# A change to a kernel

A Trainium2 kernel in Tile for eight cores. Each change is traced through the code before it is run; then its result is given, and at the end why.

## The inputs

From the reference program:

~~~python
D_MODEL = 1024
BATCH = 1
SEQ = 512
DEPTH = 2
DEC_BATCH = 1
DEC_SEQ = 512
PAST_LEN = 128
N_MIXERS = 2
N_A_LAYERS = (DEPTH + 1) // 2
N_B_LAYERS = DEPTH // 2
HEAD_DIM = 64
DILATION_PAIRS = ((128, 1), (512, 4), (2048, 16))
N_GROUPS_A = len(DILATION_PAIRS)
HEADS_PER_GROUP = 4
N_HEADS_A = N_GROUPS_A * HEADS_PER_GROUP
ATTN_WIDTH = N_HEADS_A * HEAD_DIM
CHUNK = 128
GATE_WIDTH = D_MODEL
N_SPATIAL_GROUPS = 8
SPATIAL_GROUP_WIDTH = GATE_WIDTH // N_SPATIAL_GROUPS
D_FF = 2816
CONV_WIDTH = 3
EPS = 1e-6
NEG_INF = -1e30
kernel_name = 'hybrid_dilated_attn_chunk_gmlp_encoder'
_drawn_inputs = setup_float32
def setup_float32(seed: int = 0) -> dict:
    key = jax.random.key(0)
    ks = jax.random.split(key, 18)
    f32 = jnp.float32
    def nrm(k, shape, scale):
        return jax.random.normal(k, shape, f32) * scale
    def gain(k, shape):
        return 1.0 + 0.02 * jax.random.normal(k, shape, f32)
    return {
        'x_prompt': nrm(ks[0], (BATCH, SEQ, D_MODEL), 1.0),
        'x_sample': nrm(ks[1], (DEC_BATCH, DEC_SEQ, D_MODEL), 1.0),
        'attn_norm_g': gain(ks[2], (N_A_LAYERS, D_MODEL)),
        'attn_w_qkv': nrm(ks[3], (N_A_LAYERS, D_MODEL, 3 * ATTN_WIDTH), D_MODEL ** -0.5),
        'attn_q_norm_g': gain(ks[4], (N_A_LAYERS, HEAD_DIM)),
        'attn_k_norm_g': gain(ks[5], (N_A_LAYERS, HEAD_DIM)),
        'attn_w_o': nrm(ks[6], (N_A_LAYERS, ATTN_WIDTH, D_MODEL), ATTN_WIDTH ** -0.5),
        'gmlp_norm_g': gain(ks[7], (N_B_LAYERS, D_MODEL)),
        'gmlp_w_in': nrm(ks[8], (N_B_LAYERS, D_MODEL, 2 * GATE_WIDTH), D_MODEL ** -0.5),
        'gmlp_v_norm_g': gain(ks[9], (N_B_LAYERS, GATE_WIDTH)),
        'gmlp_w_spatial': nrm(ks[10], (N_B_LAYERS, N_SPATIAL_GROUPS, CHUNK, CHUNK), CHUNK ** -0.5),
        'gmlp_b_spatial': gain(ks[11], (N_B_LAYERS, N_SPATIAL_GROUPS, CHUNK)),
        'gmlp_w_out': nrm(ks[12], (N_B_LAYERS, GATE_WIDTH, D_MODEL), GATE_WIDTH ** -0.5),
        'ffn_norm_g': gain(ks[13], (DEPTH, D_MODEL)),
        'ffn_w_up': nrm(ks[14], (DEPTH, D_MODEL, 2 * D_FF), D_MODEL ** -0.5),
        'ffn_conv_w': nrm(ks[15], (DEPTH, CONV_WIDTH, 2 * D_FF), CONV_WIDTH ** -0.5),
        'ffn_conv_b': nrm(ks[16], (DEPTH, 2 * D_FF), 0.02),
        'ffn_w_down': nrm(ks[17], (DEPTH, D_FF, D_MODEL), D_FF ** -0.5),
    }
def setup_float32(seed=0):
    import zlib
    import numpy as np
    out = dict(_drawn_inputs(seed))
    spreads = {}
    factors = {'attn_norm_g': 8.0,
     'attn_q_norm_g': 8.0,
     'attn_k_norm_g': 8.0,
     'gmlp_norm_g': 3.43,
     'gmlp_v_norm_g': 24.827,
     'gmlp_b_spatial': 24.855,
     'ffn_conv_b': 11.968,
     'ffn_norm_g': 8.0}
    for name, (base, spread) in spreads.items():
        noise = np.random.default_rng([zlib.crc32(name.encode()), seed]).standard_normal(out[name].shape)
        drawn = base * np.exp(spread * noise) if base else spread * noise
        out[name] = __import__('jax').numpy.asarray(drawn.astype(out[name].dtype))
    for name, factor in factors.items():
        out[name] = (out[name] * factor).astype(out[name].dtype)
    return out
def setup_inputs():
    return {k: jnp.asarray(v).astype(jnp.bfloat16) for k, v in setup_float32(0).items()}
~~~

## The kernel

This version passes the check below. Parts that the changes do not touch are left out, as marked.

~~~python
import ml_dtypes
import numpy as np
from concourse import bass, mybir
from concourse.kernels.custom_comms.operand import DstId, remote_transfer
from concourse.libnrt import (
    TRN2_NUM_CORES_PER_NODE as NODE,
    PhysicalAddress,
    get_dma_mask_from_physical,
    logical_to_physical_core_id,
)
BF = mybir.dt.bfloat16
F32 = mybir.dt.float32
F16 = mybir.dt.float16
OP = mybir.AluOpType
AF = mybir.ActivationFunctionType
ENG = mybir.EngineType
AX = mybir.AxisListType
EPS = 1e-6
PHYS = [[logical_to_physical_core_id(lg, nid, trn_type="TRN2") for lg in range(NODE)] for nid in range(2)]
def input_shard_spec():
    return {"ffn_w_down": (None, "hbm", None)}
def _tables():
# ... lines 23 to 33 left out
    for i in range(4):
        for g in range(3):
            sl[i, :, g] = slopes[g * 4 + i]
    ident = np.eye(128, dtype=np.float32)
    cst = np.concatenate([ident, nd], axis=1).astype(ml_dtypes.bfloat16)
    return cst, sl
def kernel(tc, ins, outs):
    nc = tc.nc
    PE, ACT, DVE, POOL, SP = nc.tensor, nc.scalar, nc.vector, nc.gpsimd, nc.sync
    cst_np, sl_np = _tables()
    cst_d = nc.inline_tensor(cst_np, name="cst_tab")
    sl_d = nc.inline_tensor(sl_np, name="slope_tab")
    pid = SP.partition_id()
    hh = pid & 1
    head = pid & 3
    pid_g = POOL.partition_id()
    bq_g = (pid_g >> 1) & 1
    from contextlib import ExitStack
    with ExitStack() as es:
        sb = es.enter_context(tc.sbuf_pool(name="sb", bufs=1))
        psx = es.enter_context(ExitStack())
        ps_ = [psx.enter_context(tc.psum_pool(name="ps", bufs=1))]
        p1n = [3]
        def T(shape, dt=BF, name=None, bufs=None, pool=None, tag=None):
            kw = {}
            if bufs is not None:
                kw["bufs"] = bufs
            if tag is not None:
                kw["tag"] = tag
            return (pool or sb).tile(list(shape), dt, name=name, **kw)
        def P1(shape, dt=F32, name="p1"):
            return ps_[0].tile(list(shape), dt, name=name, tag="b1", bufs=p1n[0])
        def warm(n):
            pt = ps_[0].tile([128, 4, 128], F32, name="pwm", tag="wm", bufs=1)
            for _ in range(n):
                PE.matmul(pt[:], ones32[:], ones32[:].unsqueeze(1).to_broadcast([128, 4, 128]), start=True, stop=True)
        def P2(shape, dt=F32, name="p2"):
            return ps_[0].tile(list(shape), dt, name=name, tag="b2", bufs=2)
# ... lines 72 to 79 left out
        cst = T([128, 10 * 128], name="cst")
        ident = cst[:, 0:128]
        nd = cst[:, 128:]
        ident16 = T([128, 128], F16, name="ident16")
        ones32 = T([128, 128], name="ones32")
        ones1 = T([128, 1], name="ones1")
        mhalf = T([128, 24], F32, name="mhalf")
        wsT = T([128, 4, 128], name="wsT")
        gv = T([128, 512], name="gv")
        gcol = T([128, 4, 8], F32, name="gcol")
        qkcol = T([128, 2], F32, name="qkcol")
        bscol = T([128, 4], F32, name="bscol")
# ... lines 92 to 94 left out
        NS = 24
        cc = es.enter_context(
            tc.collective(
                replica_groups=[list(range(8))],
# ... lines 99 to 104 left out
        def arms(engines=(ENG.Pool,)):
            for arm in tc.SwitchCoreId(list(engines), n=2 * NODE):
                phys = PHYS[arm.node_id_4 & 1]
                lg = arm.logical
                yield arm, lg % 8, lg - lg % 8, phys
        def xfer(arm, phys, base, dst_rank, src, dst, sem, engines=None):
            pd = phys[base + dst_rank]
            pa = PhysicalAddress.from_phys(pd)
            m = get_dma_mask_from_physical(arm.pa.phys, pd)
            if engines is not None:
                m &= engines
            return remote_transfer(
# ... lines 117 to 119 left out
                src=src,
                dst=dst,
            )
        def send_pair(dst, src):
            sem = free_sems.pop(0)
            for arm, r, base, phys in arms():
                cc.remote_dma_fused([xfer(arm, phys, base, r ^ 1, src, dst, sem)])
            return sem
        order = tc.manual_schedule(engines={ENG.PE, ENG.Activation, ENG.DVE, ENG.Pool, ENG.SP})
        es.enter_context(order)
        ap_ = ExitStack()
        at = ap_.enter_context(tc.sbuf_pool(name="at", bufs=1))
        lp = [at]
        xn = T([128, 4, 1024], name="xn", pool=at)
        wqk = T([128, 8, 6, 64], name="wqk", pool=at)
        wvr = T([128, 8, 3, 64], name="wvr", pool=at)
        wgq = T([128, 8, 384], F16, name="wgq", pool=at)
        wgv = T([128, 8, 192], F16, name="wgv", pool=at)
        wo = T([128, 2, 3, 1024], name="wo", pool=at)
        xT = T([128, 8, 512], name="xT", pool=at)
        xown = T([128, 8, 256], name="xown", pool=at)
        grow = T([8, 4, 128], name="grow", pool=at)
        qkrow = T([2, 64], name="qkrow", pool=at)
        ACT.dma_start(out=cst[:, 0:128], in_=cst_d[:, 0:128])
        def load_x(bs):
            with tc.If(pid < 4) as cnd:
                for b in bs:
                    SP.dma_start(out=xn[:, b], in_=ins["x_prompt"][0].rearrange("(p b) d -> p b d", b=4)[:, b])
            with cnd.Else():
                for b in bs:
                    SP.dma_start(out=xn[:, b], in_=ins["x_sample"][0].rearrange("(p b) d -> p b d", b=4)[:, b])
        wq_v = ins["attn_w_qkv"][0].rearrange("(k p) (s i d) -> p k s i d", p=128, i=4, d=64)
        load_x((0, 1))
        slope = T([128, 3], F32, name="slope", pool=at)
        SP.dma_start(out=slope[:], in_=sl_d[bass.ds(head, 1)][0])
        for k in range(4):
            SP.dma_start(out=wqk[:, k], in_=wq_v[:, k, 0:6, bass.ds(head, 1), :])
        load_x((2,))
        ACT.dma_start(out=grow[:, 0], in_=ins["attn_norm_g"][0].rearrange("(k p) -> k p", p=128))
        for j, nm in enumerate(("attn_q_norm_g", "attn_k_norm_g")):
            ACT.dma_start(out=qkrow[j : j + 1, :], in_=ins[nm][0:1, :])
        ACT.dma_start(out=grow[:, 1], in_=ins["gmlp_norm_g"][0].rearrange("(k p) -> k p", p=128))
        ACT.dma_start(out=grow[:, 2:4], in_=ins["ffn_norm_g"].rearrange("l (k p) -> k l p", p=128))
        for k in range(4, 8):
            SP.dma_start(out=wqk[:, k], in_=wq_v[:, k, 0:6, bass.ds(head, 1), :])
        load_x((3,))
        for g in range(3):
            SP.dma_start(out=wvr[:, :, g], in_=wq_v[:, :, 6 + g, bass.ds(head, 1), :].rearrange("p k i d -> p k (i d)"))
        SP.dma_start(out=cst[:, 128:], in_=cst_d[:, 128:])
        bsrow = T([4, 128], name="bsrow", pool=at)
        SP.dma_start(out=bsrow[:], in_=ins["gmlp_b_spatial"][0][bass.ds(hh * 4, 4), :])
        crow = [T([11, 4, 2, 128], name=f"crow{l}", pool=at) for l in range(2)]
        for l in range(2):
            for t in range(3):
                cv = ins["ffn_conv_w"][l, t].rearrange("(s e m c) -> m s e c", s=2, e=2, m=11)
                SP.dma_start(out=crow[l][:, t], in_=cv[:, :, bass.ds(hh, 1), :])
            cv = ins["ffn_conv_b"][l].rearrange("(s e m c) -> m s e c", s=2, e=2, m=11)
            SP.dma_start(out=crow[l][:, 3], in_=cv[:, :, bass.ds(hh, 1), :])
        wo_v = ins["attn_w_o"][0].rearrange("(g j r) d -> r j g d", g=3, j=2)
        for j in range(2):
            for g in range(3):
                SP.dma_start(out=wo[:, j, g], in_=wo_v[:, j, g])
        GROUPS = [(0, 2), (2, 2), (4, 2), (6, 2), (8, 2), (10, 1)]
        def load_up_group(l, gi, gate=None):
            v = ins["ffn_w_up"][l].rearrange("(k p) (s f) -> p k s f", p=128, s=2)
            m0, n = GROUPS[gi]
            pairt = []
            for s in range(2):
                w = T([128, 8, n * 128], name=f"wup{l}_{m0}_{s}", tag="wup", bufs=12)
                if gate is not None:
                    gate.memset(w[:, 0:8:4, 0:1], 0.0)
                for k0 in (0, 4):
                    SP.dma_start(out=w[:, k0 : k0 + 4], in_=v[:, k0 : k0 + 4, s, bass.ds(hh * 1408 + m0 * 128, n * 128)])
                pairt.append(w)
            return pairt
        wup0 = [load_up_group(0, 0), load_up_group(0, 1)]
        DVE.memset(ones32[:], 32.0)
        DVE.memset(ones1[:], 1.0)
        DVE.memset(mhalf[:], -0.5)
        for l in range(2):
            POOL.memset(halo[l][:], 0.0)
        dummy = T([128, 1], name="dummy")
        DVE.memset(dummy[:], 0.0)
        ACT.activation(dummy[:], dummy[:], AF.Exp)
        warm(12)
        ssx = T([128, 4], F32, name="ssx", pool=at)
        qn = [T([128, 6, 64], F16, name=f"qn{b}", pool=at) for b in range(4)]
        vn_ = [T([128, 192], name=f"v{b}", pool=at) for b in range(4)]
        qkT = T([64, 2, 3, 4, 128], F16, name="qkT", pool=at)
        s6s = [T([128, 6], F32, name=f"s6{b}", pool=at) for b in range(4)]
        pws = [T([128, 6], F32, name=f"pws{b}", pool=at) for b in range(4)]
        ee = T([128, 4], F32, name="ee", pool=at)
        vx = T([128, 4], F32, name="vx", pool=at)
        vpw = T([128, 4], F32, name="vpw", pool=at)
        xTv = xT[:].rearrange("p k (u b) -> p k b u", b=4)
        def x_transpose(b):
            for hf in range(2):
                pt = (P2 if hf or b == 3 else P1)([128, 4, 128], BF, name=f"pxT{b}{hf}")
                for k in range(4):
                    PE.transpose(pt[:, k], xn[:, b, (4 * hf + k) * 128 : (4 * hf + k + 1) * 128], ident)
                if hf == 0:
                    DVE.tensor_copy(xTv[:, 0:4, b], pt[:])
                else:
                    ACT.copy(xTv[:, 4:8, b], pt[:])
        def x_square(b):
            jk = xown[:, 4 * (b // 2) : 4 * (b // 2) + 4].rearrange("p a t -> p (a t)")
            ACT.activation(jk, xn[:, b], AF.Square, accum_out=ssx[:, b : b + 1])
        def col_transpose(dst, row, n):
            pt = P1([128, 8], BF, name="pcol")
            cols = row.shape[1]
            PE.transpose(pt[:cols, :n], row, ident[:n, :n])
            DVE.tensor_copy(dst, pt[:cols, :n])
        def gain_consts():
            pt = P1([128, 4, 8], BF, name="pcolg")
            for j in range(1, 4):
                PE.transpose(pt[:, j], grow[:, j], ident[:8, :8])
            DVE.tensor_copy(gcol[:, 1:4], pt[:, 1:4])
        pq = [None] * 4
        def qk_mm(bs, mid=None, mk=4):
            for b in bs:
                pq[b] = P1([128, 6, 64], name=f"pqk{b}") if b < 3 else ps_[0].tile([128, 6, 64], F32, name="pqk3", tag="wm", bufs=1)
            for k in range(8):
                for b in bs:
                    PE.matmul(pq[b][:].rearrange("p a d -> p (a d)"), xTv[:, k, b], wgq[:, k], start=(k == 0), stop=(k == 7))
                if k == mk and mid is not None:
                    mid()
        sqt_ = [None] * 4
        def qk_sq(b):
            sqt_[b] = T([128, 6, 64], F32, name=f"sqq{b}", pool=at, tag="sqq", bufs=2)
            ACT.activation(sqt_[b][:], pq[b][:], AF.Square)
        def qk_stat(b):
            DVE.tensor_scalar(ee[:, b : b + 1], ssx[:, b : b + 1], 64 * EPS / 1024, 64 * EPS * EPS, op0=OP.mult, op1=OP.add)
            DVE.tensor_reduce(s6s[b][:], sqt_[b][:], AX.X, OP.add)
            DVE.tensor_scalar(s6s[b][:], s6s[b][:], ee[:, b : b + 1], None, op0=OP.add)
        def qk_pow(b, t=None):
            c = slice(0, 6) if t is None else slice(3 * t, 3 * t + 3)
            POOL.tensor_tensor(pws[b][:, c], s6s[b][:, c], mhalf[:, c], op=OP.pow)
        qraw = [None] * 4
        qr_t = T([128, 4, 3, 64], F32, name="qr_t", tag="x13")
        def q_raw(b):
            qraw[b] = qr_t[:, b - 1]
            ACT.copy(qraw[b], pq[b][:, 0:3])
        def qk_norm(b, t=None):
            c = slice(0, 6) if t is None else slice(3 * t, 3 * t + 3)
            n = c.stop - c.start
            src = qraw[b] if t == 0 and qraw[b] is not None else pq[b][:, c]
            DVE.tensor_tensor(qn[b][:, c], src, pws[b][:, c].unsqueeze(2).to_broadcast([128, n, 64]), op=OP.mult)
        pvv = [None, None]
        def v_mm(b):
            if b % 2 == 0:
                pvv[b // 2] = P1([128, 2, 192], name=f"pvv{b}") if b == 0 else ps_[0].tile([128, 2, 192], F32, name="pvv2", tag="wm", bufs=1)
            for k in range(8):
                PE.matmul(pvv[b // 2][:, b % 2], xTv[:, k, b], wgv[:, k], start=(k == 0), stop=(k == 7))
        def qk_t(b, t):
            pt = (P1, P2)[t]([64, 3, 128], F16, name=f"pqkT{b}{t}")
            for a in range(3):
                PE.transpose(pt[:, a], qn[b][:, 3 * t + a], ident16[:])
            if t == 0 and b == 2:
                ACT.activation(qkT[:, 0, :, b], pt[:], AF.Copy, scale=qkcol[0:64, 0:1])
            elif t == 0:
                DVE.tensor_scalar(qkT[:, 0, :, b], pt[:], qkcol[0:64, 0:1], None, op0=OP.mult)
            else:
                ACT.copy(qkT[:, 1, :, b], pt[:])
        stage = [T([64, 2, 3, 128], name=f"stage{c}", pool=at) for c in range(2)]
        Pr, Zs, Dz, PTs, Ss = [None] * 4, [None] * 4, [None] * 4, [None] * 4, [None] * 4
        def s_parts(b):
            S = Ss[b]
            return [
                (S[:, 0:512], qkT[:, 0, 0, b], qkT[:, 1, 0].rearrange("p a c -> p (a c)"), nd[:, (3 - b) * 128 : (7 - b) * 128]),
                (S[:, 512:640], qkT[:, 0, 1, b], qkT[:, 1, 1, b], nd[:, 7 * 128 : 8 * 128]),
                (S[:, 640:768], qkT[:, 0, 2, b], qkT[:, 1, 2, b], nd[:, 8 * 128 : 9 * 128]),
            ]
        def bias(b):
            Ss[b] = P2([128, 768], name=f"S{b}")
            for g, (o, q, k, n) in enumerate(s_parts(b)):
                PE.matmul(o, dhi[:, g], n, start=(g < 2), stop=False)
        def scores(b):
            for g, (o, q, k, n) in enumerate(s_parts(b)):
                PE.matmul(o, q, k, start=False, stop=(g != 1))
        def smax(b):
            S = Ss[b]
            nm = T([128, 1], F32, name=f"nm{b}", pool=at)
            Zs[b] = T([128, 1], F32, name=f"zs{b}", pool=at)
            DVE.tensor_reduce(nm[:], S[:], AX.X, OP.max, negate=True)
            Pr[b] = T([128, 768], name=f"pr{b}", pool=at, tag="pr", bufs=2)
            ACT.activation(Pr[b][:], S[:], AF.Exp, bias=nm[:], scale=1.0, accum_out=Zs[b][:])
        def inv_z(b):
            rz = T([128, 1], F32, name=f"rz{b}", pool=at)
            DVE.reciprocal(rz[:], Zs[b][:])
            Dz[b] = T([128, 128], F16, name=f"dz{b}", pool=at, tag="dz", bufs=2)
            DVE.tensor_scalar(Dz[b][:], ident16[:], rz[:], 32.0, op0=OP.mult, op1=OP.mult)
        def ptr(b):
            pt = [P1([128, 3, 128], name=f"pPT{b}_{e}") for e in range(2)]
            PTs[b] = T([128, 6, 128], name=f"PT{b}", pool=at, tag="PT", bufs=2)
            for j in range(6):
                PE.matmul(pt[j // 3][:, j % 3], Pr[b][:, j * 128 : (j + 1) * 128], Dz[b][:], start=True, stop=True)
            ACT.copy(PTs[b][:, 0:3], pt[0][:])
            DVE.tensor_copy(PTs[b][:, 3:6], pt[1][:])
        def pv(b):
            po = P1([64, 3, 128], name=f"po{b}")
            for j in range(4):
                PE.matmul(po[:, 0], vn_[j][:, 0:64], PTs[b][:, j], start=(j == 0), stop=(j == 3))
            PE.matmul(po[:, 1], vn_[b][:, 64:128], PTs[b][:, 4], start=True, stop=True)
            PE.matmul(po[:, 2], vn_[b][:, 128:192], PTs[b][:, 5], start=True, stop=True)
            o = stage[b // 2][:].rearrange("d h g (u v) -> d v g h u", v=2)[:, b & 1]
            if b == 2:
                ACT.copy(o, po[:].rearrange("d g (h u) -> d g h u", h=2))
            else:
                DVE.tensor_copy(o, po[:].rearrange("d g (h u) -> d g h u", h=2))
        def send_o(c):
# ... lines 330 to 336 left out
                            arm, phys, base, (r & 4) + j,
                            stage[c][:, j >> 1],
                            oT[(i % 2) * 64 : (i % 2) * 64 + 64, i // 2, c],
                            sem,
                            engines=0x1111 << j,
                        )
                    )
                cc.remote_dma_fused(ts)
            return sem
        x_transpose(0)
        DVE.tensor_copy(ident16[:], ident)
        col_transpose(gcol[:, 0], grow[:, 0], 8)
        x_transpose(1)
        col_transpose(qkcol[0:64, :], qkrow[:], 2)
        DVE.tensor_scalar(qkcol[0:64, 0:1], qkcol[0:64, 0:1], qkcol[0:64, 1:2], 8.0, op0=OP.mult, op1=OP.mult)
        gain_consts()
        x_square(0)
        x_square(1)
        x_square(2)
        def wgq_scale(k0, k1):
            for k in range(k0, k1):
                DVE.tensor_scalar(wgq[:, k], wqk[:, k].rearrange("p a d -> p (a d)"), gcol[:, 0, k : k + 1], None, op0=OP.mult)
        def wgv_scale(k0, k1, eng=DVE):
            for k in range(k0, k1):
                eng.tensor_scalar(wgv[:, k], wvr[:, k].rearrange("p a d -> p (a d)"), gcol[:, 0, k : k + 1], None, op0=OP.mult)
        dhi = T([128, 3, 128], F16, name="dhi", pool=at)
        for g in range(3):
            POOL.tensor_scalar(dhi[:, g], ident, slope[:, g : g + 1], None, op0=OP.mult)
        wgq_scale(0, 8)
        qk_mm((0, 1), lambda: x_transpose(2))
        qk_sq(0)
        qk_sq(1)
        qk_stat(0)
        qk_pow(0)
        qk_mm((2,), lambda: x_transpose(3), 1)
        qk_stat(1)
        qk_pow(1, 1)
        wgv_scale(0, 8)
        qk_sq(2)
        x_square(3)
        qk_stat(2)
        qk_pow(2, 1)
        qk_norm(0)
        qk_mm((3,))
        qk_sq(3)
        qk_stat(3)
        qk_pow(3, 1)
        q_raw(1)
        q_raw(2)
        qk_t(0, 1)
        qk_norm(1, 1)
        v_mm(0)
        DVE.tensor_scalar(vx[:], ssx[:], 1024 * EPS, None, op0=OP.add)
        qk_pow(1, 0)
        POOL.tensor_tensor(vpw[:], vx[:], mhalf[:, 0:4], op=OP.pow)
        qk_norm(2, 1)
        qk_t(0, 0)
        qk_t(1, 1)
        qk_t(2, 1)
        qk_norm(3, 1)
        qk_t(3, 1)
        q_raw(3)
        bias(0)
        qk_pow(2, 0)
        qk_pow(3, 0)
        for h in range(2):
            for q in range(2):
                POOL.tensor_copy(xown[:, 4 * q : 4 * q + 4, h * 128 : h * 128 + 128], xT[:, 4 * q : 4 * q + 4, bass.ds(bq_g * 256 + h * 128, 128)])
        pw_ = {}
        x1T = T([128, 8, 256], name="x1T", tag="x13")
        xo_v = xown[:].rearrange("p k (u c v) -> p k c u v", c=2, v=2)
        def w_o(c, dh, pool=None):
            pt = P1([128, 4, 128], name=f"pwo{c}{dh}")
            pw_[c, dh] = pt
            for e in range(4):
                d = 4 * dh + e
                for j in range(2):
                    for g in range(3):
                        PE.matmul(
                            pt[:, e], wo[:, j, g, d * 128 : (d + 1) * 128], oT[:, j, c, g],
                            start=(j == 0 and g == 0), stop=False,
                        )
                PE.matmul(pt[:, e].rearrange("p (u v) -> p u v", v=2), ident, xo_v[:, d, c], start=False, stop=True)
        def cat(t, c):
            return t.rearrange("p (u c v) -> p c u v", c=2, v=2)[:, c]
        def x1_out(c, dh, F):
            pt = pw_[c, dh]
            xg = F.xg
            if dh == 1:
                x1c = xn[:, 2 + c, 0:512].rearrange("p (k t) -> p k t", k=4)
            sq = F.sq_half(c, dh)
            ds_ = slice(4 * dh, 4 * dh + 4)
            o = x1T[:, ds_].rearrange("p d (u c v) -> p c d u v", c=2, v=2)[:, c]
            if dh == 0:
                src = pt
                ACT.activation(sq, pt[:], AF.Square)
            else:
                src = x1c
                DVE.tensor_copy(x1c, pt[:])
                DVE.tensor_tensor(sq, x1c, x1c, op=OP.mult)
            for e in range(4):
                d = 4 * dh + e
                i = src[:, e].rearrange("p (u v) -> p u v", v=2)
                dst = cat(xg[:, d, 1:257], c)
                if dh == 0:
                    ACT.activation(dst, i, AF.Copy, scale=gcol[:, 2, d : d + 1])
                else:
                    DVE.tensor_scalar(dst, i, gcol[:, 2, d : d + 1], None, op0=OP.mult)
            if dh == 0:
                ACT.copy(o, pt[:].rearrange("p d (u v) -> p d u v", v=2))
            else:
                POOL.tensor_copy(o, x1c.rearrange("p d (u v) -> p d u v", v=2))
        NR = 4
        class Ffn:
            def __init__(self, l, xg, hT, gT, X, wup):
                self.l, self.xg, self.hT, self.gT, self.X, self.wup = l, xg, hT, gT, X, wup
                self.raw, self.yr, self.sqt, self.pn = {}, {}, [None, None], None
            def w_of(self, m, s):
                gi = m // 2
                return self.wup[gi][s], m - GROUPS[gi][0]
            def raw_mm(self, m, cols, new):
                for s in range(2):
                    if new:
                        self.raw[m, s] = P1([128, 256], name=f"pr{self.l}_{m}_{s}")
                    w, mi = self.w_of(m, s)
                    for k in range(8):
                        PE.matmul(
                            cols(self.raw[m, s][:]), w[:, k, mi * 128 : (mi + 1) * 128], cols(self.xg[:, k, 1:257]),
                            start=(k == 0), stop=(k == 7),
                        )
            def raw_save(self, m):
                for s in range(2):
                    y = T([128, 258], name=f"yr{self.l}_{m}_{s}", pool=lp[0], tag=f"yr{m}{s}", bufs=1)
                    POOL.memset(y[:, 0:258:257], 0.0)
                    ACT.copy(y[:, 1:257], self.raw[m, s][:])
                    self.yr[m, s] = y
            def sq_half(self, c, dh):
                if dh == 0:
                    self.sqt[c] = xn[:, c].rearrange("p (k t) -> p k t", k=8)
                return self.sqt[c][:, 4 * dh : 4 * dh + 4]
            def sq(self, c):
                X = self.X[:, :, c * 128 : (c + 1) * 128]
                self.sqt[c] = T([128, 8, 128], name=f"sqf{self.l}{c}", pool=lp[0], tag=f"sq{c}", bufs=1)
                DVE.tensor_tensor(self.sqt[c][:], X, X, op=OP.mult)
            def pss(self, c):
                if self.pn is None:
                    self.pn = P1([128, 2], name=f"pn{self.l}")
                for k in range(8):
                    PE.matmul(self.pn[:, c : c + 1], self.sqt[c][:, k], ones1[:], start=(k == 0), stop=(k == 7))
            def rstd(self):
                l = self.l
                sse = T([128, 2], F32, name=f"sse{l}", pool=lp[0])
                DVE.tensor_scalar(sse[:], self.pn[:], 1024 * EPS, None, op0=OP.add)
                pw = T([128, 2], F32, name=f"pwf{l}", pool=lp[0])
                POOL.tensor_tensor(pw[:], sse[:], mhalf[:, 0:2], op=OP.pow)
                self.dg = T([128, 2, 128], name=f"dgf{l}", pool=lp[0])
                for c in range(2):
                    DVE.tensor_scalar(self.dg[:, c], ident, pw[:, c : c + 1], None, op0=OP.mult)
# ... lines 495 to 514 left out
            def scale_raw(self, m):
                for s in range(2):
                    y = self.yr[m, s]
                    DVE.tensor_tensor(y[:, 1:257], y[:, 1:257], Rt[self.l][:], op=OP.mult)
            def halo_in(self):
                cc.wait_inc(self.sem, 16, acquire=[halo[self.l][:]])
            def h_scale(self):
                l = self.l
                for q in range(2):
                    ks = slice(4 * q, 4 * q + 4)
                    DVE.tensor_tensor(
                        self.hT[:, ks, 1:257], self.xg[:, ks, 1:257],
                        Rt[l][:].unsqueeze(1).to_broadcast([128, 4, 256]), op=OP.mult,
                    )
            def h_edge(self):
                DVE.tensor_copy(self.hT[:, :, 0:258:257].rearrange("p k s -> p s k"), halo[self.l][:])
# ... lines 531 to 542 left out
            def conv_raw(self, m):
                self.conv(m, [self.yr[m, s][:] for s in range(2)], True)
            def edge_fix(self, m):
                acc = self.racc[m]
                for s in range(2):
                    DVE.tensor_tensor(acc[s][:, 0:256:255], acc[s][:, 0:256:255], self.yh[:, :, m, s], op=OP.add)
            def full(self, m):
                pts = []
                for s in range(2):
                    pt = P1([128, 258], name=f"pu{self.l}_{m}_{s}")
                    pts.append(pt[:])
                    w, mi = self.w_of(m, s)
                    for k in range(8):
                        PE.matmul(pt[:], w[:, k, mi * 128 : (mi + 1) * 128], self.hT[:, k], start=(k == 0), stop=(k == 7))
                self.conv(m, pts)
            racc = {}
            def conv(self, m, pts, raw=False):
                l = self.l
                cw = lambda t, s: ccol[l][:, t, s, m : m + 1]
# ... lines 562 to 587 left out
            def silu(self):
                if self.pend is None:
                    return
                m, acc = self.pend
                self.pend = None
                sg = T([128, 256], name=f"sg_{self.l}_{m}", pool=lp[0], tag="sg", bufs=2)
                ACT.activation(sg[:], acc[0][:], AF.Silu)
                (DVE if m == 10 else POOL).tensor_tensor(self.gT[:, m], sg[:], acc[1][:], op=OP.mult)
            def run(self, cb, gate, between=None):
                full = lambda t: t
                self.raw_mm(0, cb, False)
                self.raw_save(0)
                self.pss(1)
                self.rstd()
                self.raw_mm(1, cb, False)
                self.raw_save(1)
                self.bcast(gate)
                self.scale_raw(0)
                self.h_scale()
                self.raw_mm(2, full, True)
                self.conv_raw(0)
                self.scale_raw(1)
                self.raw_save(2)
                self.raw_mm(3, full, True)
                self.halo_in()
                self.h_edge()
# ... lines 614 to 629 left out
                for m in range(5, 11):
                    self.full(m)
                    if m == 6 and between is not None:
                        between()
                self.silu()
            def silu_raw(self, m):
                pend, self.pend = self.pend, (m, self.racc[m])
                self.silu()
                self.pend = pend
        def partial_out(psum, dh, xprev, rcv, snd, t, c):
            ds_ = slice(4 * dh, 4 * dh + 4)
            ACT.copy(snd[:, ds_], psum[:])
            DVE.tensor_tensor(t[:, ds_], psum[:], xprev[:, ds_, c * 128 : (c + 1) * 128], op=OP.add)
            return send_pair(rcv[:, ds_], snd[:, ds_])
        h0T = T([128, 8, 258], name="h0T", tag="hT")
        xg0 = T([128, 8, 258], name="xg0", tag="xg")
        gT0 = T([128, 11, 256], name="gT0", tag="gT")
        F0 = Ffn(0, xg0, h0T, gT0, x1T, wup0)
        def v_out(c):
            for b in (2 * c, 2 * c + 1):
                ACT.activation(vn_[b][:], pvv[c][:, b % 2], AF.Copy, scale=vpw[:, b : b + 1])
        def conv_consts():
            pt = P1([128, 2, 8, 16], BF, name="pcc")
            for l in range(2):
                for t in range(4):
                    for s in range(2):
                        PE.transpose(pt[:, l, t * 2 + s, 0:11], crow[l][:, t, s], ident[:11, :11])
            for l in range(2):
                DVE.tensor_copy(ccol[l][:].rearrange("p t s m -> p (t s) m"), pt[:, l, :, 0:11])
        qk_norm(1, 0)
        scores(0)
        smax(0)
        qk_t(1, 0)
        v_mm(1)
        bias(1)
        v_out(0)
        scores(1)
        qk_norm(2, 0)
        smax(1)
        v_mm(2)
        qk_t(2, 0)
        inv_z(0)
        qk_norm(3, 0)
        inv_z(1)
        qk_t(3, 0)
        ptr(0)
        bias(2)
        scores(2)
        smax(2)
        v_mm(3)
        v_out(1)
        ptr(1)
        bias(3)
        scores(3)
        inv_z(2)
        smax(3)
        warm(1)
        pv(0)
        pv(1)
        semA = send_o(0)
        inv_z(3)
        ptr(2)
        warm(1)
        ptr(3)
        pv(2)
        warm(1)
        pv(3)
        semB = send_o(1)
        ACT.activation(dummy[:], dummy[:], AF.Silu)
        cc.wait_inc(semA, 16, acquire=[oT[:, :, 0]])
        w_o(0, 0)
        x1_out(0, 0, F0)
        w_o(0, 1)
        x1_out(0, 1, F0)
        psx.close()
        ps_[0] = es.enter_context(tc.psum_pool(name="ps8", bufs=1, reuse_waits="tile"))
        p1n[0] = 7
        ca = lambda t: cat(t, 0)
        cb = lambda t: cat(t, 1)
        cc.wait_inc(semB, 16, acquire=[oT[:, :, 1]])
        w_o(1, 0)
        x1_out(1, 0, F0)
        w_o(1, 1)
        x1_out(1, 1, F0)
        F0.pss(0)
        F0.raw_mm(0, ca, True)
        conv_consts()
        col_transpose(bscol[:], bsrow[:], 4)
        F0.raw_mm(1, ca, True)
        wup0.append(load_up_group(0, 2, DVE))
        ap_.close()
        lp[0] = es.enter_context(tc.sbuf_pool(name="late", bufs=1, reuse_waits="tile"))
        win = T([128, 8, 2, 512], name="win", pool=lp[0])
        wout = T([128, 4, 1024], name="wout", pool=lp[0])
# ... lines 724 to 726 left out
        def gate0():
            SP.dma_start(out=wsn[:], in_=ins["gmlp_w_spatial"][0].rearrange("g p q -> p g q")[:, bass.ds(hh * 4, 4), :])
            SP.dma_start(out=gvr[:], in_=ins["gmlp_v_norm_g"][0:1, bass.ds(hh * 512, 512)].to_broadcast([128, 512]))
            for gi in range(3, 6):
                wup0.append(load_up_group(0, gi, DVE if gi == 3 else None))
            dv = ins["ffn_w_down"][0].rearrange("(m p) d -> p m d", p=128)
            for m in range(0, 11, 2):
                SP.dma_start(out=wdn0[:, m : min(11, m + 2)], in_=dv[:, m : min(11, m + 2)])
            win_v = ins["gmlp_w_in"][0].rearrange("(k p) (s f) -> p k s f", p=128, s=2)
            for s in (1, 0):
                for k0 in range(0, 8, 2):
                    SP.dma_start(out=win[:, k0 : k0 + 2, s], in_=win_v[:, k0 : k0 + 2, s, bass.ds(hh * 512, 512)])
        def spatial_consts():
            pt = P1([128, 4, 128], BF, name="pws")
            for g in range(4):
                PE.transpose(pt[:, g], wsn[:, g], ident)
            DVE.tensor_copy(wsT[:], pt[:])
            DVE.tensor_scalar(gv[:], gvr[:], 32.0, None, op0=OP.mult)
        F0.run(cb, gate0, spatial_consts)
        ACT.activation(dummy[:], dummy[:], AF.Gelu_apprx_tanh)
        tt = [T([128, 8, 128], name=f"tt{c}", pool=lp[0]) for c in range(2)]
        snd = [T([128, 8, 128], name=f"snd{c}", pool=lp[0]) for c in range(2)]
# ... lines 749 to 755 left out
        def resid_in(c, t, rcv, sems_, Xn, xg, gidx):
            for q in range(2):
                ks = slice(4 * q, 4 * q + 4)
                cc.wait_inc(sems_[q], 16, acquire=[rcv[:, ks]])
                DVE.tensor_tensor(Xn[:, ks, c * 128 : (c + 1) * 128], t[:, ks], rcv[:, ks], op=OP.add)
                for k in range(4 * q, 4 * q + 4):
                    src = Xn[:, k, c * 128 : (c + 1) * 128]
                    if k % 2 == 0:
                        ACT.activation(xg[:, k], src, AF.Copy, scale=gcol[:, gidx, k : k + 1])
                    else:
                        DVE.tensor_scalar(xg[:, k], src, gcol[:, gidx, k : k + 1], None, op0=OP.mult)
        def g_in(c):
            resid_in(c, tt[c], rcv0[c], sem0[c], x2T, xgm[c], 1)
            sqg[c] = T([128, 8, 128], name=f"sqg{c}", pool=lp[0], tag=f"sq{c}", bufs=1)
            X = x2T[:, :, c * 128 : (c + 1) * 128]
            DVE.tensor_tensor(sqg[c][:], X, X, op=OP.mult)
# ... lines 772 to 806 left out
        def g_u(c):
            pu_ = P1([128, 512], name=f"pgu{c}")
            for k in range(8):
                PE.matmul(pu_[:], xgm[c][:, k], win[:, k, 0], start=(k == 0), stop=(k == 7))
            ACT.activation(ut[c][:], pu_[:], AF.Gelu_apprx_tanh, scale=scg[c][:])
        def v_stat(c):
            DVE.tensor_tensor_reduce(vg[c][:], vt[c][:], vt[c][:], 1.0, 0.0, OP.mult, OP.add, ssv[c][:])
            sem = send_pair(rcvv[c][:], ssv[c][:])
            DVE.tensor_tensor(vg[c][:], vt[c][:], gv[:], op=OP.mult)
            return sem
        def v_norm(c, sem):
            cc.wait_inc(sem, 16, acquire=[rcvv[c][:]])
            st = T([128, 1], F32, name=f"st{c}", pool=lp[0])
            DVE.tensor_scalar(st[:], ssv[c][:], rcvv[c][:], 1024 * EPS, op0=OP.add, op1=OP.add)
            rv = T([128, 1], F32, name=f"rv{c}", pool=lp[0])
            POOL.tensor_tensor(rv[:], st[:], mhalf[:, 0:1], op=OP.pow)
            vq = vt[c]
            DVE.tensor_scalar(vq[:], vg[c][:], rv[:], None, op0=OP.mult)
            return vq
        def g_spatial(c, vq):
            pS = P1([128, 4, 128], name=f"pS{c}")
            y = T([128, 4, 128], name=f"y{c}", pool=lp[0], tag="y", bufs=2)
            for g in range(4):
                PE.matmul(pS[:, g], wsT[:, g], vq[:, g * 128 : (g + 1) * 128], start=True, stop=True)
            for g in range(4):
                DVE.scalar_tensor_tensor(y[:, g], pS[:, g], bscol[:, g : g + 1], ut[c][:, g * 128 : (g + 1) * 128], op0=OP.add, op1=OP.mult)
            return y
        def g_yt(c, y):
            yT = T([128, 4, 128], name=f"yT{c}", pool=lp[0], tag="yT", bufs=2)
            for hf in range(2):
                pt = P1([128, 2, 128], BF, name=f"pyT{c}{hf}")
                for g in range(2):
                    PE.transpose(pt[:, g], y[:, 2 * hf + g], ident)
                o = yT[:, 2 * hf : 2 * hf + 2]
                if hf == 0:
                    ACT.copy(o, pt[:])
                else:
                    DVE.tensor_copy(o, pt[:])
            return yT
        semg = [[None, None], [None, None]]
        tg = [T([128, 8, 128], name=f"tg{c}", pool=lp[0]) for c in range(2)]
        def g_out(c, yT, dhs=(0, 1)):
            for dh in dhs:
                po = P1([128, 4, 128], name=f"pgo{c}{dh}")
                for d in range(4 * dh, 4 * dh + 4):
                    for g in range(4):
                        PE.matmul(po[:, d - 4 * dh], wout[:, g, d * 128 : (d + 1) * 128], yT[:, g], start=(g == 0), stop=(g == 3))
                semg[c][dh] = partial_out(po, dh, x2T, rcvg[c], snd[c], tg[c], c)
# ... lines 855 to 895 left out
        def gate1():
            wup1.append(load_up_group(1, 5, DVE))
            dv = ins["ffn_w_down"][1].rearrange("(m p) d -> p m d", p=128)
            for half, off in ((1, (1 - hh) * 512), (0, hh * 512)):
                for m0 in range(0, 11, 3):
                    m1 = min(11, m0 + 3)
                    SP.dma_start(out=wdn1[:, m0:m1, half * 512 : half * 512 + 512], in_=dv[:, m0:m1, bass.ds(off, 512)])
# ... lines 903 to 908 left out
        def other_half(c):
            cs = slice(c * 128, (c + 1) * 128)
            po = P1([128, 512], name=f"pfo{c}")
            for m in range(11):
                PE.matmul(po[:], gT1[:, m, cs], wdn1[:, m, 512:1024], start=(m == 0), stop=(m == 10))
            sf = snd[c][:, 0:4].rearrange("p d t -> p (d t)")
            ACT.copy(sf, po[:])
            semf[c] = send_pair(rcvf[c][:], sf)
# ... lines 917 to 932 left out
        def n_inc(phys, base):
            to = phys[base]
            return sum(bin(get_dma_mask_from_physical(phys[base + j], to)).count("1") for j in range(1, 8))
        def store(c, f0, f1, sem):
            for arm, r, base, phys in arms((ENG.Pool, ENG.SP)):
                if r == 0:
                    cc.wait_inc(sem, n_inc(phys, base), acquire=[finR[:, c, :, f0:f1]])
                    for a in range(2):
                        o = outs[a][0].rearrange("(b c p) (e f) -> c p b e f", b=2, c=2, e=2)[c][:, :, :, f0:f1]
                        i = finR[:, c, a * 4 : a * 4 + 4, f0:f1].rearrange("p (b e) f -> p b e f", b=2)
                        if f1 - f0 == 512:
                            SP.dma_start(out=o, in_=i)
                        else:
                            for e in range(2):
                                SP.dma_start(out=o[:, :, e], in_=i[:, :, e])
# ... lines 948 to 956 left out
~~~

## The check

Each version is built for the chip and then run in the instruction-level simulator with its race detector on. The run must end, and the outputs must be finite and agree with the reference within bounds. A version can fail by a data race, a semaphore race, a deadlock, NaN or inf, wrong values, a read of memory that it has not written, or a refusal by the build. The simulator fills memory that was never written with NaN and refuses most reads of bytes that still belong to an earlier tile. Tile gives a tile its slot at its first write; tiles of one tag take their slots in the order in which the code first writes them, while other ready work may be reordered; a deadlock over slots is found when the kernel is built.

## Change 1, to the kernel above

~~~diff
--- before.py
+++ after.py
@@ -47,13 +47,13 @@
     hh = pid & 1
     head = pid & 3
     pid_g = POOL.partition_id()
-    bq_g = (pid_g >> 1) & 1
+    bq = (pid >> 1) & 1
     from contextlib import ExitStack
     with ExitStack() as es:
         sb = es.enter_context(tc.sbuf_pool(name="sb", bufs=1))
         psx = es.enter_context(ExitStack())
         ps_ = [psx.enter_context(tc.psum_pool(name="ps", bufs=1))]
-        p1n = [3]
+        p1n = [2]
         def T(shape, dt=BF, name=None, bufs=None, pool=None, tag=None):
             kw = {}
             if bufs is not None:
@@ -133,14 +133,15 @@
         xn = T([128, 4, 1024], name="xn", pool=at)
         wqk = T([128, 8, 6, 64], name="wqk", pool=at)
         wvr = T([128, 8, 3, 64], name="wvr", pool=at)
-        wgq = T([128, 8, 384], F16, name="wgq", pool=at)
-        wgv = T([128, 8, 192], F16, name="wgv", pool=at)
         wo = T([128, 2, 3, 1024], name="wo", pool=at)
-        xT = T([128, 8, 512], name="xT", pool=at)
-        xown = T([128, 8, 256], name="xown", pool=at)
+        xT = T([128, 4, 8, 128], F16, name="xT", pool=at)
+        xo = T([128, 2, 1024], name="xo", pool=at)
         grow = T([8, 4, 128], name="grow", pool=at)
         qkrow = T([2, 64], name="qkrow", pool=at)
         ACT.dma_start(out=cst[:, 0:128], in_=cst_d[:, 0:128])
+        dummy = T([128, 1], name="dummy")
+        DVE.memset(dummy[:], 0.0)
+        ACT.activation(dummy[:], dummy[:], AF.Exp)
         def load_x(bs):
             with tc.If(pid < 4) as cnd:
                 for b in bs:
@@ -175,6 +176,14 @@
                 SP.dma_start(out=crow[l][:, t], in_=cv[:, :, bass.ds(hh, 1), :])
             cv = ins["ffn_conv_b"][l].rearrange("(s e m c) -> m s e c", s=2, e=2, m=11)
             SP.dma_start(out=crow[l][:, 3], in_=cv[:, :, bass.ds(hh, 1), :])
+        def load_own(x):
+            for c in range(2):
+                v = x[0].rearrange("(h u c v) d -> h c u v d", h=2, c=2, v=2)
+                SP.dma_start(out=xo[:, c], in_=v[bass.ds(bq, 1), c][0])
+        with tc.If(pid < 4) as cnd:
+            load_own(ins["x_prompt"])
+        with cnd.Else():
+            load_own(ins["x_sample"])
         wo_v = ins["attn_w_o"][0].rearrange("(g j r) d -> r j g d", g=3, j=2)
         for j in range(2):
             for g in range(3):
@@ -198,11 +207,13 @@
         DVE.memset(mhalf[:], -0.5)
         for l in range(2):
             POOL.memset(halo[l][:], 0.0)
-        dummy = T([128, 1], name="dummy")
-        DVE.memset(dummy[:], 0.0)
-        ACT.activation(dummy[:], dummy[:], AF.Exp)
+        pcol0 = P1([128, 8], BF, name="pcol0")
+        pvv = [ps_[0].tile([128, 2, 192], F32, name="pvv0", tag="v", bufs=1), None]
+        pq = [None] * 4
+        pxt = {(b, hf): ps_[0].tile([128, 4, 128], BF, name=f"pxT{b}{hf}", tag="q", bufs=4) for hf in range(2) for b in range(2)}
         warm(12)
         ssx = T([128, 4], F32, name="ssx", pool=at)
+        junk = T([128, 1024], name="junk", pool=at)
         qn = [T([128, 6, 64], F16, name=f"qn{b}", pool=at) for b in range(4)]
         vn_ = [T([128, 192], name=f"v{b}", pool=at) for b in range(4)]
         qkT = T([64, 2, 3, 4, 128], F16, name="qkT", pool=at)
@@ -211,21 +222,21 @@
         ee = T([128, 4], F32, name="ee", pool=at)
         vx = T([128, 4], F32, name="vx", pool=at)
         vpw = T([128, 4], F32, name="vpw", pool=at)
-        xTv = xT[:].rearrange("p k (u b) -> p k b u", b=4)
-        def x_transpose(b):
+        def x_transpose(b, acth):
             for hf in range(2):
-                pt = (P2 if hf or b == 3 else P1)([128, 4, 128], BF, name=f"pxT{b}{hf}")
+                pt = pxt.get((b, hf)) or P1([128, 4, 128], BF, name=f"pxT{b}{hf}")
+                ks = slice(4 * hf, 4 * hf + 4)
                 for k in range(4):
                     PE.transpose(pt[:, k], xn[:, b, (4 * hf + k) * 128 : (4 * hf + k + 1) * 128], ident)
-                if hf == 0:
-                    DVE.tensor_copy(xTv[:, 0:4, b], pt[:])
+                if hf == 0 or not acth:
+                    DVE.tensor_tensor(xT[:, b, ks], pt[:], gcol[:, 0, ks].unsqueeze(2).to_broadcast([128, 4, 128]), op=OP.mult)
                 else:
-                    ACT.copy(xTv[:, 4:8, b], pt[:])
+                    for k in range(4):
+                        ACT.activation(xT[:, b, 4 + k], pt[:, k], AF.Copy, scale=gcol[:, 0, 4 + k : 5 + k])
         def x_square(b):
-            jk = xown[:, 4 * (b // 2) : 4 * (b // 2) + 4].rearrange("p a t -> p (a t)")
-            ACT.activation(jk, xn[:, b], AF.Square, accum_out=ssx[:, b : b + 1])
-        def col_transpose(dst, row, n):
-            pt = P1([128, 8], BF, name="pcol")
+            ACT.activation(junk[:], xn[:, b], AF.Square, accum_out=ssx[:, b : b + 1])
+        def col_transpose(dst, row, n, pt=None):
+            pt = pt or P1([128, 8], BF, name="pcol")
             cols = row.shape[1]
             PE.transpose(pt[:cols, :n], row, ident[:n, :n])
             DVE.tensor_copy(dst, pt[:cols, :n])
@@ -234,13 +245,12 @@
             for j in range(1, 4):
                 PE.transpose(pt[:, j], grow[:, j], ident[:8, :8])
             DVE.tensor_copy(gcol[:, 1:4], pt[:, 1:4])
-        pq = [None] * 4
         def qk_mm(bs, mid=None, mk=4):
             for b in bs:
-                pq[b] = P1([128, 6, 64], name=f"pqk{b}") if b < 3 else ps_[0].tile([128, 6, 64], F32, name="pqk3", tag="wm", bufs=1)
+                pq[b] = ps_[0].tile([128, 6, 64], F32, name=f"pqk{b}", tag="q", bufs=4)
             for k in range(8):
                 for b in bs:
-                    PE.matmul(pq[b][:].rearrange("p a d -> p (a d)"), xTv[:, k, b], wgq[:, k], start=(k == 0), stop=(k == 7))
+                    PE.matmul(pq[b][:].rearrange("p a d -> p (a d)"), xT[:, b, k], wqk[:, k].rearrange("p a d -> p (a d)"), start=(k == 0), stop=(k == 7))
                 if k == mk and mid is not None:
                     mid()
         sqt_ = [None] * 4
@@ -264,14 +274,16 @@
             n = c.stop - c.start
             src = qraw[b] if t == 0 and qraw[b] is not None else pq[b][:, c]
             DVE.tensor_tensor(qn[b][:, c], src, pws[b][:, c].unsqueeze(2).to_broadcast([128, n, 64]), op=OP.mult)
-        pvv = [None, None]
         def v_mm(b):
-            if b % 2 == 0:
-                pvv[b // 2] = P1([128, 2, 192], name=f"pvv{b}") if b == 0 else ps_[0].tile([128, 2, 192], F32, name="pvv2", tag="wm", bufs=1)
+            if b == 2:
+                pvv[1] = ps_[0].tile([128, 2, 192], F32, name="pvv2", tag="wm", bufs=1)
             for k in range(8):
-                PE.matmul(pvv[b // 2][:, b % 2], xTv[:, k, b], wgv[:, k], start=(k == 0), stop=(k == 7))
-        def qk_t(b, t):
-            pt = (P1, P2)[t]([64, 3, 128], F16, name=f"pqkT{b}{t}")
+                PE.matmul(pvv[b // 2][:, b % 2], xT[:, b, k], wvr[:, k].rearrange("p a d -> p (a d)"), start=(k == 0), stop=(k == 7))
+        def v_out(c):
+            for b in (2 * c, 2 * c + 1):
+                ACT.activation(vn_[b][:], pvv[c][:, b % 2], AF.Copy, scale=vpw[:, b : b + 1])
+        def qk_t(b, t, pt=None):
+            pt = pt or P1([64, 3, 128], F16, name=f"pqkT{b}{t}")
             for a in range(3):
                 PE.transpose(pt[:, a], qn[b][:, 3 * t + a], ident16[:])
             if t == 0 and b == 2:
@@ -343,35 +355,28 @@
                     )
                 cc.remote_dma_fused(ts)
             return sem
-        x_transpose(0)
+        col_transpose(gcol[:, 0], grow[:, 0], 8, pcol0)
+        x_transpose(0, True)
         DVE.tensor_copy(ident16[:], ident)
-        col_transpose(gcol[:, 0], grow[:, 0], 8)
-        x_transpose(1)
+        x_transpose(1, True)
         col_transpose(qkcol[0:64, :], qkrow[:], 2)
         DVE.tensor_scalar(qkcol[0:64, 0:1], qkcol[0:64, 0:1], qkcol[0:64, 1:2], 8.0, op0=OP.mult, op1=OP.mult)
         gain_consts()
         x_square(0)
         x_square(1)
-        x_square(2)
-        def wgq_scale(k0, k1):
-            for k in range(k0, k1):
-                DVE.tensor_scalar(wgq[:, k], wqk[:, k].rearrange("p a d -> p (a d)"), gcol[:, 0, k : k + 1], None, op0=OP.mult)
-        def wgv_scale(k0, k1, eng=DVE):
-            for k in range(k0, k1):
-                eng.tensor_scalar(wgv[:, k], wvr[:, k].rearrange("p a d -> p (a d)"), gcol[:, 0, k : k + 1], None, op0=OP.mult)
         dhi = T([128, 3, 128], F16, name="dhi", pool=at)
         for g in range(3):
             POOL.tensor_scalar(dhi[:, g], ident, slope[:, g : g + 1], None, op0=OP.mult)
-        wgq_scale(0, 8)
-        qk_mm((0, 1), lambda: x_transpose(2))
+        qk_mm((0, 1), lambda: x_transpose(2, False))
         qk_sq(0)
         qk_sq(1)
+        x_square(2)
         qk_stat(0)
         qk_pow(0)
-        qk_mm((2,), lambda: x_transpose(3), 1)
+        qk_mm((2,), lambda: x_transpose(3, True), 2)
+        v_mm(0)
         qk_stat(1)
         qk_pow(1, 1)
-        wgv_scale(0, 8)
         qk_sq(2)
         x_square(3)
         qk_stat(2)
@@ -383,28 +388,33 @@
         qk_pow(3, 1)
         q_raw(1)
         q_raw(2)
+        qk_norm(1, 1)
+        v_mm(1)
         qk_t(0, 1)
-        qk_norm(1, 1)
-        v_mm(0)
         DVE.tensor_scalar(vx[:], ssx[:], 1024 * EPS, None, op0=OP.add)
+        POOL.tensor_tensor(vpw[:], vx[:], mhalf[:, 0:4], op=OP.pow)
         qk_pow(1, 0)
-        POOL.tensor_tensor(vpw[:], vx[:], mhalf[:, 0:4], op=OP.pow)
         qk_norm(2, 1)
+        v_mm(2)
         qk_t(0, 0)
         qk_t(1, 1)
         qk_t(2, 1)
         qk_norm(3, 1)
         qk_t(3, 1)
+        v_mm(3)
         q_raw(3)
+        v_out(0)
+        v_out(1)
+        psx.close()
+        psx2 = es.enter_context(ExitStack())
+        ps_[0] = psx2.enter_context(tc.psum_pool(name="psb", bufs=1, reuse_waits="tile"))
+        p1n[0] = 3
+        pt10 = P1([64, 3, 128], F16, name="pqkT10")
         bias(0)
         qk_pow(2, 0)
         qk_pow(3, 0)
-        for h in range(2):
-            for q in range(2):
-                POOL.tensor_copy(xown[:, 4 * q : 4 * q + 4, h * 128 : h * 128 + 128], xT[:, 4 * q : 4 * q + 4, bass.ds(bq_g * 256 + h * 128, 128)])
         pw_ = {}
         x1T = T([128, 8, 256], name="x1T", tag="x13")
-        xo_v = xown[:].rearrange("p k (u c v) -> p k c u v", c=2, v=2)
         def w_o(c, dh, pool=None):
             pt = P1([128, 4, 128], name=f"pwo{c}{dh}")
             pw_[c, dh] = pt
@@ -416,7 +426,7 @@
                             pt[:, e], wo[:, j, g, d * 128 : (d + 1) * 128], oT[:, j, c, g],
                             start=(j == 0 and g == 0), stop=False,
                         )
-                PE.matmul(pt[:, e].rearrange("p (u v) -> p u v", v=2), ident, xo_v[:, d, c], start=False, stop=True)
+                PE.matmul(pt[:, e], xo[:, c, d * 128 : (d + 1) * 128], ident, start=False, stop=True)
         def cat(t, c):
             return t.rearrange("p (u c v) -> p c u v", c=2, v=2)[:, c]
         def x1_out(c, dh, F):
@@ -645,9 +655,6 @@
         xg0 = T([128, 8, 258], name="xg0", tag="xg")
         gT0 = T([128, 11, 256], name="gT0", tag="gT")
         F0 = Ffn(0, xg0, h0T, gT0, x1T, wup0)
-        def v_out(c):
-            for b in (2 * c, 2 * c + 1):
-                ACT.activation(vn_[b][:], pvv[c][:, b % 2], AF.Copy, scale=vpw[:, b : b + 1])
         def conv_consts():
             pt = P1([128, 2, 8, 16], BF, name="pcc")
             for l in range(2):
@@ -659,25 +666,20 @@
         qk_norm(1, 0)
         scores(0)
         smax(0)
-        qk_t(1, 0)
-        v_mm(1)
+        qk_t(1, 0, pt10)
         bias(1)
-        v_out(0)
         scores(1)
         qk_norm(2, 0)
         smax(1)
-        v_mm(2)
         qk_t(2, 0)
         inv_z(0)
         qk_norm(3, 0)
         inv_z(1)
-        qk_t(3, 0)
-        ptr(0)
         bias(2)
         scores(2)
+        ptr(0)
+        qk_t(3, 0)
         smax(2)
-        v_mm(3)
-        v_out(1)
         ptr(1)
         bias(3)
         scores(3)
@@ -701,7 +703,7 @@
         x1_out(0, 0, F0)
         w_o(0, 1)
         x1_out(0, 1, F0)
-        psx.close()
+        psx2.close()
         ps_[0] = es.enter_context(tc.psum_pool(name="ps8", bufs=1, reuse_waits="tile"))
         p1n[0] = 7
         ca = lambda t: cat(t, 0)
~~~

### Trace

1. The diff in order.
   - `bq_g` on POOL becomes `bq = (pid >> 1) & 1` on SP.
   - `p1n` goes from 3 to 2.
   - `wgq`, `wgv` and `xown` go. `xT` becomes F16 `[128, 4, 8, 128]`, and `xo [128, 2, 1024]` arrives.
   - `dummy` and its Exp move to the front of the ACT stream.
   - `load_own` fills `xo` under an If.
   - `pcol0` (tag b1), `pvv0` (tag v, 1) and four `pxt` (tag q, 4) are declared. `junk` arrives.
   - `x_transpose` now multiplies by `gcol[:, 0]`. `x_square` writes `junk`.
   - `pq` moves to tag q. `qk_mm` and `v_mm` read the raw `wqk` and `wvr`. `qk_t` uses only P1.
   - `v_mm` and `v_out` move early. `psx` closes early, and pool `psb` opens with `p1n` 3 and `pt10`.
   - `w_o` takes its residual from `xo`. `ptr(0)` and `qk_t(3, 0)` move after `scores(2)`, and `psx2.close()` comes before `ps8`.

2. PSUM space. Pool `ps` holds b1 2, v 1, q 4, wm 1 = 8 banks; each tile is at most 2 KiB. Does any P2 still land in `ps`? `x_transpose` and `qk_t` no longer call it; the only printed P2 caller is `bias`, whose first call follows the opening of `psb`. Pool `psb` holds b1 3, b2 two tiles of 768·4 = 3072 bytes (2 banks each, 4 in all) and wm 1 for `warm(1)`: 8 banks. Both fit the eight banks.

3. Slots of tag q. The first writes are `pxt` (0,0), (0,1), (1,0), (1,1), then pq0 to pq3. pq0 and pq1 need slots of `pxt` tiles whose readers are the gain multiplies in `x_transpose(0)` and `x_transpose(1)`, coded before `qk_mm((0, 1), ...)`. pq2 and pq3 take the other two. No q tile follows, so pq values last until the pool closes. No wait points at later code.

4. Slots of tag b1 in `ps`, two of them. The order is pcol0, pcol, pcolg, pxT20, pxT21, pxT30, pxT31, pqkT01, pqkT00, pqkT11, pqkT21, pqkT31. Each is drained by a copy right after its writes.
   - Middle trip: `x_transpose(3, True)` runs at k = 2 of `qk_mm((2,), ...)`. Its tiles need pxT20 and pxT21 read, and both DVE multiplies were coded in the earlier `qk_mm`.
   - On ACT, `qk_sq(0)`, `qk_sq(1)` and `x_square(2)` come before the four scaled copies of pxT31. They need pq0, pq1 and xn only: pq0 and pq1 are finished earlier on PE, and xn is loaded by DMA. No cycle exists.

5. Tags wm and v. pwm is written by `warm(12)`, then pvv2 by `v_mm(2)`; pvv2 has its reader `v_out(1)` before the close. pvv0 takes b = 0 then b = 1 in one bank. The second start clears the bank's bits, as the Trainium skill's PSUM page describes, but group b = 0 has already ended at k = 7, and its data are not cleared. This holds.

6. Closing `ps` early. Which later code would read a `ps` tile? `qk_norm(1, 0)`, `(2, 0)` and `(3, 0)` run after the close. They choose `qraw[b] if t == 0 and qraw[b] is not None`, and `q_raw(1)`, `q_raw(2)`, `q_raw(3)` all precede `psx.close()`. `qk_norm(0)` and every `(b, 1)` norm precede it too. `v_out(0)` and `v_out(1)` were moved in front of it, and `vpw` is written before them from `ssx` of all four squares. No reader remains.

7. Slots in `psb`. `pt10` is declared early but first written in `qk_t(1, 0, pt10)`, which is also the first b1 write. Next come pqkT20, pPT0_0, pPT0_1, pqkT30, pPT1_0 and so on, each consumed at once. For b2, S2 needs S0, last read in `smax(0)`; S3 needs S1, last read in `smax(1)`. Both are earlier in code. Overlap with older banks is covered by `reuse_waits="tile"`, the option with which `ps8` also takes over banks.

8. Ring buffers around the reordered `ptr(0)`. Tag pr has two slots: Pr2 is written in `smax(2)` and needs Pr0, read in `ptr(0)`, now just above it. Pr3 needs `ptr(1)`, before `smax(3)`. Dz2 in `inv_z(2)` follows `ptr(0)`, and PT2 in `ptr(2)` follows `pv(0)`. For sqq, `qk_sq(2)` follows `qk_stat(0)` and `qk_sq(3)` follows `qk_stat(1)`. All point backwards.

9. Scores operands. `scores(2)` needs `qkT[:, 0, :, 2]` from `qk_t(2, 0)`, above it, and all four key blocks from the `(b, 1)` transposes before the close. `qk_t(3, 0)` now sits after `scores(2)`, but before `scores(3)`, its first reader. Nothing is read unwritten.

10. Gain folding. `gcol[:, 0]` must exist before `x_transpose(0)`: `col_transpose(gcol[:, 0], grow[:, 0], 8, pcol0)` now comes first. The product is (x·g)·W in place of x·(g·W), for both q/k and v, so g is applied once. With g near 8 the F16 range is ample. `ssx` still squares raw `xn`. The DVE multiply has one PSUM input and one SBUF broadcast; the ACT form has a `[128, 1]` F32 scale. PSUM reads may be of any dtype. The matmuls pair an F16 stationary with a BF moving operand, the same pairing as `dhi` with `nd` in `bias`.

11. Token order. `xn` puts token 4u+b at partition u, so `xT[:, b, k]` column u is token 4u+b, equal to the old `xTv[:, k, b]`. The own half: the old column 2u+v of part c is token 256·bq + 4u + 2c + v. The new source `"(h u c v) d -> h c u v d"` has u = 64, and row 2u+v of `xo[:, c]` is token 256h + 4u + 2c + v. At u = 63, c = 1, v = 1, h = 1 that is 511. The same rows in the same order.

12. Residual matmul. `PE.matmul(pt[:, e], xo[:, c, d*128...], ident, start=False, stop=True)` gives xo.T @ I, that is d by token, into the region the six `wo` matmuls opened. It accumulates where they set the bits. The e groups are sequential, so a later start does not hurt an earlier one. Shapes are 128 by 128. Correct.

13. The `xo` DMA. Destination `[128, 1024]`, source `v[bass.ds(bq, 1), c][0]` = `[64, 2, 1024]`. Is a rank difference refused? Element counts and flat order agree. The kernel already has `wqk[:, k]` `[128, 6, 64]` from `[128, 6, 1, 64]`, so shapes need not be literally equal, though that case differs by a unit dimension only. The Trainium skill does not state a builder rule. The DMA page's chip-side rule concerns SBUF patterns stepping partitions in later dims; here the split is on the DRAM side and SBUF keeps partitions in dim 0. A small doubt stays open.

14. Control and engines. `bq` derives from SP's `pid` and is used only in SP DMAs. `load_own` writes `xo` in both branches, as `load_x` writes `xn`. The dropped POOL copies were the only printed users of `bq_g` and `xown`. `dummy` is written by DVE before ACT reads it, both early, with no dependence on DMAs.

15. SBUF. Removed: 6144 + 3072 + 4096. Added: 4096 + 2048. `xT` stays 8192 bytes. The total falls, so no sum is needed. `xo` is last read in `w_o(1, 1)`, before `ap_.close()`.

16. `pt = pt or P1(...)` and `pxt.get(...) or P1(...)` depend on the truth value of a tile object; nothing printed suggests a false or raising one. Were it false, the spare handle would never be written and P1 would serve.

17. Weighing. No printed line gives a race, cycle or wrong index. Semaphores and remote sends are untouched. The riskiest new access is the `xo` load: its order is closed by the token map of step 11, while its shape mismatch is the one residual way to a build refusal. The early pool change is closed by the `q_raw` and `v_out` calls before `psx.close()`. The forecast is a pass.

Verdict before the run: it passes the check (chance of passing: 82 in 100).

### Result

The version passed the check.

## Why change 1 passed

A near version deadlocked:

~~~text
concourse.bass_interp.DeadlockException: Deadlock detected!
Core 0, ins I-465, BassTilePoolBoundary (release boundary of pool ps) from kernel.py::404 deadlocked waiting for instruction I-497, InstActivation from kernel.py::656 to complete in instruction I-465
Core 0, ins I-465, BassTilePoolBoundary (release boundary of pool ps) from kernel.py::404 deadlocked waiting for instruction I-498, InstActivation from kernel.py::656 to complete in instruction I-465
Core 0, ins I-465, BassTilePoolBoundary (release boundary of pool ps) from kernel.py::404 deadlocked waiting for instruction I-7859, BassTileRelease from test.py::544 to start in instruction I-465
[cut]
~~~

From that version to this one (the hunks that bear on the fault; 6 others are left out):

~~~diff
--- before.py
+++ after.py
@@ -281,4 +280,7 @@
             for k in range(8):
                 PE.matmul(pvv[b // 2][:, b % 2], xT[:, b, k], wvr[:, k].rearrange("p a d -> p (a d)"), start=(k == 0), stop=(k == 7))
+        def v_out(c):
+            for b in (2 * c, 2 * c + 1):
+                ACT.activation(vn_[b][:], pvv[c][:, b % 2], AF.Copy, scale=vpw[:, b : b + 1])
         def qk_t(b, t, pt=None):
             pt = pt or P1([64, 3, 128], F16, name=f"pqkT{b}{t}")
@@ -402,4 +404,6 @@
         v_mm(3)
         q_raw(3)
+        v_out(0)
+        v_out(1)
         psx.close()
         psx2 = es.enter_context(ExitStack())
@@ -652,7 +656,4 @@
         gT0 = T([128, 11, 256], name="gT0", tag="gT")
         F0 = Ffn(0, xg0, h0T, gT0, x1T, wup0)
-        def v_out(c):
-            for b in (2 * c, 2 * c + 1):
-                ACT.activation(vn_[b][:], pvv[c][:, b % 2], AF.Copy, scale=vpw[:, b : b + 1])
         def conv_consts():
             pt = P1([128, 2, 8, 16], BF, name="pcc")
@@ -668,10 +669,8 @@
         qk_t(1, 0, pt10)
         bias(1)
-        v_out(0)
         scores(1)
         qk_norm(2, 0)
         smax(1)
         qk_t(2, 0)
-        v_out(1)
         inv_z(0)
         qk_norm(3, 0)
~~~

The easiest place to break was the early `psx.close()`. The release boundary of pool `ps` waits for every reader of a `ps` tile, so each of them has to be issued before it. Under `tc.manual_schedule` each engine keeps code order, so a reader coded after the close stands behind its engine's earlier work, and it cannot run if that work itself waits for the release.

The lines that keep it right are `v_out(0)` and `v_out(1)`, now placed after `q_raw(3)` and before `psx.close()`. They are the last reads of `pvv[0]` and `pvv[1]`. The qk norms coded later read `qraw`, which `q_raw` has already copied into SBUF. `vpw` is computed before `v_out` needs it.

The near version called `v_out(0)` after `bias(1)` and `v_out(1)` after `qk_t(2, 0)`, both past the close. Its message says that the release boundary of pool ps waits for `InstActivation` I-497 and I-498, both from one source line. That line, 656, is the `ACT.activation` in `v_out`: the hunk that starts at line 652 of the near version has it as its fifth line, and line 404, which the message gives for the boundary, is `psx.close()` in the hunk that starts at 402. The boundary waited for readers coded after it, which stood on ACT behind `smax(0)`, and that reads S0 of the new pool.

The rule, that a pool's release waits for every access to its tiles, comes from the message and the code. `pxt`, `junk` and the moved `dummy` do not bear on it.

On a chip. No chip run of this version is shown, and a pass in the simulator leaves that open.

The trace in hindsight. The forecast was right. Step 6 decided it: it asked which later code would read a `ps` tile, and closed that with `q_raw` and the moved `v_out` calls, the difference from the near version.

Step 14 is false where it calls the dropped POOL copies the only printed users of `xown`: `x_square` wrote its squares there and `xo_v` read it for `w_o`. The diff replaces both uses, with `junk` and `xo`, so no use of `xown` is left. Step 15 counts correctly: `xo` adds 4096 bytes and `junk` 2048, 6144 against 13312 removed.

The result settles the doubts of steps 13 and 16: the build took the `xo` load, and `pt or P1(...)` did not raise. Step 7 leaned on an assumed meaning of `reuse_waits="tile"`. Step 17 ranked the `xo` load as riskiest, above the pool close where the near version failed.

To carry over. When a change closes a PSUM pool earlier under a manual schedule, list the last access to every tile in that pool and check that each is coded before the close, or that neither it nor its engine's earlier work waits for the release.
